# A change to a kernel

A Trainium2 kernel in raw Bass. Each change is traced through the code before it is run; then its result is given, and at the end why.

## The inputs

From the reference program:

~~~python
D_MODEL = 1024
BATCH = 1
SEQ = 512
DEPTH = 1
GRID_W = 64
CTX_LEN = 256
MIX_WIDTH = D_MODEL
RWKV_WIDTH = MIX_WIDTH // 2
HEAD_SIZE = 64
RWKV_HEADS = RWKV_WIDTH // HEAD_SIZE
FNET_WIDTH = MIX_WIDTH - RWKV_WIDTH
FNET_GROUPS = 8
FNET_GROUP_W = FNET_WIDTH // FNET_GROUPS
DECAY_LORA = 64
ICLR_LORA = 64
GATE_LORA = 128
N_DIR = 2
SHIFT_WIDTH = 3 * RWKV_WIDTH + N_DIR * (DECAY_LORA + ICLR_LORA + GATE_LORA)
IN_WIDTH = SHIFT_WIDTH + FNET_WIDTH
N_EXPERTS = 32
TOP_K = 4
D_FF = D_MODEL
SWIGLU_LIMIT = 7.0
SWIGLU_ALPHA = 1.702
EXPERT_BLOCK = 128
DEEPNORM_ALPHA = (2.0 * DEPTH) ** 0.25
DEEPNORM_BETA = (8.0 * DEPTH) ** -0.25
LN_EPS = 1e-5
GN_EPS = 64e-5
DEPTH_2 = 2
HEAD_DIM = 64
Q_BLOCK = 128
ROPE_THETA = 10000.0
EPS = 1e-6
NSA_HEADS = 8
NSA_KV_GROUPS = 2
NSA_CMP_LEN = 32
NSA_CMP_STRIDE = 16
NSA_CMP_HIDDEN = 128
NSA_SEL_LEN = 64
NSA_SEL_TOPK = 16
NSA_WINDOW = 512
FORCE_SCORE = 1e9
NSA_WIDTH = NSA_HEADS * HEAD_DIM
NSA_KV_WIDTH = NSA_KV_GROUPS * HEAD_DIM
def setup_inputs(seed=0):
    out = dict(first_inputs(seed))
    for name, value in second_inputs(seed + 1).items():
        if name != "x":
            out[name + "_2"] = value
    return out
def setup_inputs(seed=0):
    import zlib
    import numpy as np
    out = dict(_drawn_inputs(seed))
    spreads = {}
    factors = {'c_ctx': 2.88,
     'b_ada': 3.591,
     'w2_decay': 8.0,
     'a0': 3.39,
     'a2_iclr': 3.948,
     'r_k': 7.457,
     'k_k': 5.135,
     'k_a': 5.708,
     'gn_g': 8.0,
     'gn_b': 8.0,
     'b_fno': 8.0,
     'b_router': 8.0,
     'b1': 8.0,
     'b2': 8.0,
     'norm_g_2': 3.075,
     'mem_norm_g_2': 8.0,
     'nsa_q_norm_2': 8.0,
     'nsa_k_norm_2': 8.0,
     'cmp_pe_k_2': 8.0,
     'cmp_pe_v_2': 4.24,
     'fox_q_norm_2': 8.0,
     'fox_k_norm_2': 8.0,
     'mem_q_norm_2': 8.0,
     'mem_k_norm_2': 8.0}
    for name, (base, spread) in spreads.items():
        noise = np.random.default_rng([zlib.crc32(name.encode()), seed]).standard_normal(out[name].shape)
        drawn = base * np.exp(spread * noise) if base else spread * noise
        out[name] = __import__('jax').numpy.asarray(drawn.astype(out[name].dtype))
    for name, factor in factors.items():
        out[name] = (out[name] * factor).astype(out[name].dtype)
    return out
~~~

## The kernel

This version passes the check below. Parts that the changes do not touch are left out, as marked.

~~~python
from contextlib import ExitStack, contextmanager
import numpy as np
import concourse.bass as bass
from concourse import mybir
F32 = mybir.dt.float32
F32R = mybir.dt.float32r
I32 = mybir.dt.int32
U32 = mybir.dt.uint32
ALU = mybir.AluOpType
ACT = mybir.ActivationFunctionType
AX_X = mybir.AxisListType.X
P = 128
D = 1024
KD = D // P
SEQ = 512
CTX = 256
TT = SEQ // P
ALLT = SEQ + CTX
TA = ALLT // P
# ... lines 20 to 22 left out
HS = 64
SHIFT = 2048
FN = 512
E = 32
TOPK = 4
CH = 64
NCH = ALLT // CH
LATCH = SEQ // CH
# ... lines 31 to 38 left out
LAYERS = 2
# ... lines 40 to 42 left out
ROW_PLACE = ((0, 0), (0, 512), (0, 1024), (0, 1536), (0, 2048), (1, 0), (1, 288))
SILU_PIECES = ((1304, 1816), (3360, 3872), (4384, 4896))
NCMP = 31
RING = 20
# ... lines 47 to 50 left out
MAXB = 64
CTX_TILES = range(4, 14)
def constants():
    p = np.arange(P)[:, None]
    f = np.arange(P)[None, :]
    same = (p // CH) == (f // CH)
    small = {
        "ident": p == f,
        "upto": p <= f,
        "before": p < f,
        "ones": np.ones((P, P)),
        "iota": np.broadcast_to(f, (P, P)),
        "causal": np.where(f <= p, 0.0, NEG),
# ... lines 64 to 72 stand in the diff
    mixing = {
        "headones": same,
        "dirs": np.concatenate([lane < step, lane <= step, lane > step, lane >= step], 1),
        "restart": np.broadcast_to(np.arange(ALLT) % CH != 0, (P, ALLT)),
        "eye2": lane == step,
        "row0": np.broadcast_to(p % 32 == 0, (P, P)),
    }
    for b in (1, 2, 4, 8, 16, 32):
        pair = (lane // (2 * b)) == (step // (2 * b))
        low = pair & ((lane // b) % 2 == 1) & ((step // b) % 2 == 0)
# ... lines 83 to 109 left out
    def pack(tables):
        at, where, parts = 0, {}, []
# ... lines 112 to 128 left out
def stage(nc, *names):
    keep = ExitStack()
    sems = [keep.enter_context(nc.semaphore(f"{n}_{LEFT['turn']}")) for n in names]
# ... lines 132 to 143 left out
def bc(ap, axis, n):
    ap = ap.unsqueeze(axis)
    shape = list(ap.shape)
    shape[axis] = n
    return ap.to_broadcast(shape)
def turn(nc, bank, ident, groups):
    with stage(nc, "turned", "evac_v", "evac_a") as (block, turned, evac_v, evac_a):
# ... lines 151 to 161 left out
        def copies(eng, g):
            dst = groups[g][1]
            return dst, bank[g % 4][0:dst.shape[0], 0:dst.size() // dst.shape[0]]
        @block.vector
        def _(dve):
            for g in range(0, len(groups), 2):
                dve.wait_ge(turned, g + 1)
                dst, src = copies(dve, g)
                dve.tensor_copy(dst, src if dst.ndim == 2 else src.rearrange("p (a b) -> p a b", a=dst.shape[1])).then_inc(evac_v, 1)
        @block.scalar
        def _(act):
            for g in range(1, len(groups), 2):
                act.wait_ge(turned, g + 1)
                dst, src = copies(act, g)
                act.activation(dst, src if dst.ndim == 2 else src.rearrange("p (a b) -> p a b", a=dst.shape[1]), ACT.Copy).then_inc(evac_a, 1)
def front(nc, A, ps, T, Q, ring, first_weights, H, spill):
    S = T["s"]
    nq = 4
    ada_names = [f"ada_in{i}" for i in range(len(ring))]
    with stage(nc, *ada_names, "lat_in", "ctx_in", "tab_in", "col_in", "ln_in", "c_in", "w_first", "sig_ready", "wide_ready", "prod", "part_out",
               "cols", "mapped", "sel_ready", "var_ready", "root_ready", "scaled", "turned", "turned_out", "normed", "spilled", "hi_done", "lo_done",
               "dve_step", "pool_step") as sems:
# ... lines 184 to 188 left out
        mv = Q["stats"][:, 0:2 * TA].rearrange("p (t s) -> p t s", s=2)
# ... lines 190 to 280 left out
            dve.tensor_reduce(Q["sel"][:, :], S("ident").rearrange("p (j q) -> p q j", q=32)[:, 0:2, :], AX_X, ALU.add).then_inc(sel_ready, 1)
# ... lines 282 to 286 left out
                dve.tensor_tensor(x[:, t, :], x[:, t, :], Q["bias"][:, :], ALU.add).then_inc(normed, 1)
# ... lines 288 to 307 left out
            def strips(n):
                pe.wait_ge(ada_in[n], 16)
                for k in range(KD):
                    j = k % 4
                    last = pe.matmul(ps[32 * j:32 * j + 32, n, :], T["cpad"][:, k, :], ring[n][:, k, :], start=(k < 4), stop=(k >= 4))
                last.then_inc(prod, 1)
            def turn_rows(g):
                t, h = groups[g]
                pe.wait_ge(scaled, t + 1)
                if g >= 3:
                    pe.wait_ge(turned_out, g - 2)
                for i in range(4):
                    at = (4 * h + i) * P
                    last = pe.transpose(ps[:, T_BANKS[g % 3], i * P:(i + 1) * P], x[:, t, at:at + P], S("ident"))
                last.then_inc(turned, 1)
# ... lines 323 to 364 left out
        mu_in, mu_ready, lat, ctx, padded, kept, dve_step, padded_used, shift_done, squashed, w_hi, w_lo, wf_zeroed, tab_in, par_in, mix_in = sems[1 + nb:]
# ... lines 366 to 493 left out
    for part in range(2):
# ... lines 495 to 497 left out
        mm = pe.matmul(ps[:, bank, m * 256:(m + 1) * 256], rows[:, k, m * P:(m + 1) * P], weights[:, k, :, :].rearrange("p s d -> p (s d)"),
                       start=(k == 0), stop=(k == KD - 1))
    return mm
def keep_head(sp, kvrows, made, l, c, kept):
    for part in range(2):
        sp.dma_start(kvrows[l, part].rearrange("(m p) (h d) -> p m h d", p=P, h=4)[:, :, c, :], made[:, :, part * P:(part + 1) * P]).then_inc(kept, 16)
def rwkv_prepare(nc, A, ps, T, W, c, memt, kvrows, kv1_in):
    S = T["s"]
# ... lines 506 to 536 left out
            def turn_rows(g):
                src, _, ts = groups[g]
                if g >= 4:
                    pe.wait_ge(turned_out, g - 3)
                for i, t in enumerate(range(ts.start, ts.stop)):
                    last = pe.transpose(ps[:, T_BANKS[g % 4], i * P:(i + 1) * P], src(t), S("ident"))
                last.then_inc(turned, 1)
# ... lines 544 to 643 left out
                dve.scalar_tensor_tensor(out=W["arow"][:, d, 0:2 * TT, 1, :], in0=chunked[0], scalar=par[:, 4 + d:5 + d],
                                         in1=chunked[1], op0=ALU.mult, op1=ALU.mult).then_inc(rk_ready, 1)
# ... lines 646 to 659 left out
                dve.tensor_tensor(W["kt"][:, d, :], W["kd"][:, d, :], W["lw"][:, d, :], ALU.mult).then_inc(rows_ready, 1)
# ... lines 661 to 676 left out
    S = T["s"]
# ... lines 678 to 684 left out
    halves = [slice(0, HS), slice(HS, P)]
# ... lines 686 to 951 left out
    S = T["s"]
    order = [[LATCH + i for i in range(NCH - LATCH)] + list(range(LATCH)),
             [NCH - 1 - i for i in range(NCH - LATCH)] + [LATCH - 1 - i for i in range(LATCH)]]
    halves = [slice(0, HS), slice(HS, P)]
# ... lines 956 to 1002 left out
                pool.tensor_tensor(W["part"][0:1, q, :], W["part"][0:1, q, :], W["adab"][:, q * 512:(q + 1) * 512], ALU.add).then_inc(part_full, 1)
# ... lines 1004 to 1103 left out
def fourier(nc, A, ps, T, B, Y, memt):
    F = T["b"]
    halves = SEQ // 2
    with stage(nc, "folded", "folded_out", "chan", "chan_out", "pos", "pos_out", "mem_in", "mg_in", "mt", "mt_out", "mean_in", "root", "memt_kept",
# ... lines 1108 to 1143 left out
        def _(pe):
# ... lines 1145 to 1158 left out
            def turn_rows(g):
                for k in range(2):
                    for m in range(2):
                        at = (2 * g + k) * P
                        last = pe.transpose(ps[:, 2 + g % 2, (2 * k + m) * P:(2 * k + m + 1) * P], Y["mem"][:, m, at:at + P], T["s"]("ident"))
                last.then_inc(mt, 1)
# ... lines 1165 to 1192 left out
def mix_out(nc, A, ps, T, spill, H, K, N, kvrows, mods, mods_kept):
    S = T["s"]
    with stage(nc, "w_in0", "w_in1", "w_in2", "w_in3", "x_in", "gate_in", "mod_in", "row_hi", "row_lo", "hi_done", "lo_done", "prod", "dve_step", "pool_step",
               "kv_in", "kv_mean", "kv_root") as sems:
        block, w_in, (x_in, gate_in, mod_in, row_hi, row_lo, hi_done, lo_done, prod, dve_step, pool_step, kv_in, kv_mean, kv_root) = sems[0], sems[1:5], sems[5:]
# ... lines 1198 to 1219 left out
            done(pool.tensor_tensor(N["both"][:, :], N["bias"][:, :], N["scale"][:, :], ALU.mult))
            done(pool.tensor_tensor(N["shift"][:, :], N["shift"][:, :], N["both"][:, :], ALU.add))
            done(pool.tensor_tensor(N["scale"][:, :], N["scale"][:, :], N["gain"][:, :], ALU.mult))
# ... lines 1223 to 1239 left out
        def _(act):
# ... lines 1241 to 1246 left out
            act.activation(N["kr"][:, :], N["kr"][:, :], ACT.Sqrt).then_inc(kv_root, 1)
        @block.vector
        def _(dve):
            done = Chain(dve, dve_step)
            for j in range(4):
                at = slice(2 * j, 2 * j + 2)
                dve.wait_ge(row_hi, j + 1)
                dve.tensor_tensor(H["lo"][:, at, :], T["mixT"][:, at, :], H["hi"][:, at, :].bitcast(F32), ALU.subtract).then_inc(row_lo, 1)
            for q in range(4):
                dve.wait_ge(hi_done, q + 1)
                dve.tensor_tensor(K["lo"][q][:, :, :], K["raw"][q][:, :, :], K["hi"][q][:, :, :].bitcast(F32), ALU.subtract).then_inc(lo_done, 1)
            heads = N["kvr"][:, :, :].rearrange("p a (h s) -> p (a h) s", s=P)
            sq = N["hT"][:, 0:4, :].rearrange("p a (h s) -> p (a h) s", s=P)
            dve.wait_ge(kv_in, 32 * LAYERS)
# ... lines 1261 to 1266 left out
            for l in range(LAYERS):
                done(dve.tensor_tensor(heads[:, 8 * l:8 * l + 8, :], heads[:, 8 * l:8 * l + 8, :], bc(N["mkg"][:, l, :], 1, 8), ALU.mult))
            dve.wait_ge(gate_in, 16)
            dve.wait_ge(x_in, 16)
            for n in range(2):
                cut = slice(n * 512, (n + 1) * 512)
                for m in range(TT):
                    dve.wait_ge(prod, TT * n + m + 1)
# ... lines 1275 to 1292 stand in the diff
            sp.dma_start(R["br"][:, :], A["b_router"]).then_inc(in_, 16)
            for g in range(EARLY):
                sp.dma_start(M["raw"][:, (g + LATE_SLOTS) % RING, :, :], piece_source(A, g // 12, g % 12)).then_inc(raw_in[g], 16)
            for t in range(TT):
                sp.wait_ge(kept, t + 1)
                sp.dma_start(spill[:, t * D:(t + 1) * D], x[:, t, :]).then_inc(saved, 16)
            for g in range(EARLY, SPENT):
                if g == EARLY:
                    sp.wait_ge(kt, 2 * LAYERS)
                if g == EARLY + 1:
                    sp.wait_ge(saved, 16 * TT)
                if g == EARLY + 3:
                    sp.wait_ge(logit, 1)
                if g == EARLY + 6:
                    sp.wait_ge(h_ready, TT)
                sp.dma_start(M["raw"][:, (g + LATE_SLOTS) % RING, :, :], piece_source(A, g // 12, g % 12)).then_inc(raw_in[g], 16)
        @block.gpsimd
        def _(pool):
# ... lines 1311 to 1321 stand in the diff
                pe.wait_ge(h_ready, t + 1)
                if t >= 2:
                    pe.wait_ge(ht_out, t - 1)
# ... lines 1325 to 1335 stand in the diff
                    for m in range(2):
                        at = (2 * (i % 2) + j) * P
                        mm = pe.transpose(ps[:, 4 + i, (2 * j + m) * P:(2 * j + m + 1) * P], N["kvr"][:, 2 * (i // 2) + m, at:at + P], S("ident"))
                mm.then_inc(kt, 1)
            turn_rows(0)
# ... lines 1341 to 1395 stand in the diff
        def _(dve):
            done = Chain(dve, dve_step)
            for t in range(TT):
                done(dve.bn_aggr(mv[:, t, :], six[:, t, :, :]))
            dve.tensor_scalar(mv[:, :, 1], mv[:, :, 1], LN_EPS, None, ALU.add).then_inc(var_ready, 1)
            dve.wait_ge(root_ready, 1)
            done(dve.reciprocal(mv[:, :, 1], mv[:, :, 1]))
            dve.scalar_tensor_tensor(out=N["minus"][:, :], in0=mv[:, :, 0], scalar=-1.0, in1=mv[:, :, 1], op0=ALU.mult, op1=ALU.mult).then_inc(scaled, 1)
            for t in range(TT):
                dve.wait_ge(normed, t + 1)
# ... lines 1406 to 1417 stand in the diff
            dve.wait_ge(dve_step, done.n)
            done(dve.tensor_copy(R["i4f"][:, :, :], R["i8"][:, :, 0:TOPK]))
            eq = R["eq"][:, :, :].rearrange("p (t k) e -> p t k e", k=TOPK)
            by_expert = R["eq"][:, :, :].rearrange("p (t k) e -> p t e k", k=TOPK)
            part = R["part"][:, :, :].rearrange("p (t k) e -> p t k e", k=TOPK)
            part_by = R["part"][:, :, :].rearrange("p (t k) e -> p t e k", k=TOPK)
# ... lines 1424 to 1477 stand in the diff
    if s < 8:
        return w1[:, 2 * (s % 4):2 * (s % 4) + 2, (s // 4) * D:(s // 4 + 1) * D]
    return w2[:, 2 * (s - 8):2 * (s - 8) + 2, :]
def experts(nc, A, ps, T, R, M, raw_in, stored, cleared, gathered, rows_in, rows_out):
    S = T["s"]
    NP, NS, EU = 12, RING, RING // int(np.gcd(RING, 12))
    HT = 64
# ... lines 1485 to 1487 left out
    with stage(nc, "used", "indexed", "bias_in", "ready", "spread", "turned", "x_out", "summed", "biased", "mixed", "sig", "acted", "at", "at_out",
               "y_out", "written") as (
            block, used, indexed, bias_in, ready, spread, turned, x_out, summed, biased, mixed, sig, acted, at, at_out, y_out, written):
        def counter(eng, name, first=0):
            r = eng.alloc_register(name)
            eng.reg_mov(r, first)
            return r, lambda top=MAXB - 1: eng.snap(r, min_val=first, max_val=top)
# ... lines 1495 to 1499 left out
        def _(sp):
            r, now = counter(sp, "sp_blocks")
            def reload(e, j, count):
                sp.reg_add(r, r, blocks_of(sp, e))
                w = now(MAXB)
                for s in range(count):
                    slot, ahead = (NP * j + s) % NS, NS + s
# ... lines 1507 to 1509 left out
                    sp.dma_start(M["raw"][:, (slot + LATE_SLOTS) % RING, :, :], piece_source(A, source, ahead % NP)).then_inc(raw_in[slot], 16)
            sp.wait_ge(gathered, 16)
            for g in range(SPENT, NS):
                sp.dma_start(M["raw"][:, (g + LATE_SLOTS) % RING, :, :], piece_source(A, g // NP, g % NP)).then_inc(raw_in[g], 16)
# ... lines 1514 to 1517 left out
            for e in range(whole * EU, E):
                left = E * NP - NS - NP * e
                if left > 0:
                    reload(e, e % EU, min(NP, left))
        @block.gpsimd
        def _(pool):
            r, now = counter(pool, "pool_blocks")
            def gather(w):
# ... lines 1526 to 1534 stand in the diff
                first_bias = A["b1"][0, mine].rearrange("(p h n) -> h p n", p=2, h=2)
                for part in range(2):
                    pool.dma_start(M["biasrow"][32 * part:P:64, :].rearrange("h (p n) -> h p n", p=2), first_bias).then_inc(bias_in, 16)
                with pool.Fori(0, blocks_of(pool, e)) as _:
                    w = now(MAXB - 2)
                    gather(w + 1)
                    pool.reg_add(r, r, 1)
        @block.tensor
        def _(pe):
# ... lines 1544 to 1547 left out
            def turn_rows(w):
                pe.wait_ge(gathered, w * 16 + 16)
                for k in range(KD // 2):
                    mm = pe.transpose(ps[:, TURNED, k * P:(k + 1) * P], M["xrow"][:, k * P:(k + 1) * P], S("ident"))
                mm.then_inc(turned, 1)
            def expert(i, j):
                e = i * EU + j
                with pe.Fori(0, blocks_of(pe, e)) as _:
                    w = now()
                    def piece(s):
                        slot, turn_no = (NP * j + s) % NS, (NP * j + s) // NS
                        pe.wait_ge(raw_in[slot], i * (16 * EU * NP // NS) + (16 * turn_no + 16))
# ... lines 1560 to 1606 left out
        def _(act):
# ... lines 1608 to 1611 left out
            def rows_turned(w):
                act.wait_ge(turned, w + 2)
                act.activation(M["xT"][:, :, :].rearrange("p (b k) s -> p k b s", b=2), ps[:, TURNED, :].rearrange("p (k b s) -> p k b s", k=4, b=2), ACT.Copy).then_inc(x_out, 1)
# ... lines 1615 to 1617 left out
            with act.Fori(0, E) as e:
                with act.Fori(0, blocks_of(act, e)) as _:
# ... lines 1620 to 1623 left out
                    def act_out(p):
                        act.wait_ge(at, 2 * w + p + 1)
                        src = ps[:, ROWS_T, 2 * p * P:2 * (p + 1) * P].rearrange("p (i h s) -> p i h s", i=2, h=2)
                        dst = M["aT"][:, 4 * p:4 * p + 4, :].rearrange("p (h i) s -> p i h s", h=2)
# ... lines 1628 to 1642 left out
        def _(dve):
            r, now = counter(dve, "dve_blocks")
            dve.memset(M["biasrow"][:, :], 0.0).then_inc(spread, 1)
            with dve.Fori(0, E) as e:
# ... lines 1647 to 1650 left out
                with dve.Fori(0, blocks_of(dve, e)) as _:
                    w = now()
                    def swiglu(p):
                        dve.wait_ge(used, w * NP + NP + 4 * p + 4)
                        u, gl, li = M["gl"][:, p, :], M["gl"][:, p, 0:512:2], M["gl"][:, p, 1:512:2]
                        dve.tensor_tensor(u, ps[:, WIDE[p], :], M["bias"][:, p * 512:(p + 1) * 512], ALU.add).then_inc(summed, 1)
# ... lines 1657 to 1664 left out
                        dve.tensor_tensor(M["arow"][:, p, :], li, M["arow"][:, p, :], ALU.mult).then_inc(acted, 1)
# ... lines 1666 to 1669 left out
    S = T["s"]
# ... lines 1671 to 1698 left out
        mv = G["stats"][:, 0:2 * TT].rearrange("p (t s) -> p t s", s=2)
# ... lines 1700 to 1725 left out
                done(dve.tensor_tensor(x[:, t, :], x[:, t, :], G["bias"][:, :], ALU.add))
# ... lines 1727 to 1734 left out
    S = T["s"]
# ... lines 1736 to 1744 left out
    place = [(Z["za"], Z["zb"])[i][:, :, a:a + width[n]] for n, (i, a) in enumerate(ROW_PLACE)]
    normed = [(place[n][:, :, a:b].rearrange("p t (h s) -> p t h s", s=size), gains, size) for n, a, b, gains, size in (
        (0, 0, 512, [(0, 8, L["qg"][:, :])], HS), (1, 256, 512, [(0, 2, L["kg"][:, 1, :]), (2, 2, L["kg"][:, 2, :])], HS),
        (2, 0, 512, [(0, 8, L["fqg"][:, :])], HS), (3, 0, 512, [(0, 8, L["fkg"][:, :])], HS), (4, 0, 512, [(0, 4, L["mqg"][:, :])], P))]
    turned = [place[0].rearrange("p t (h s) -> p t h s", s=HS), place[1][:, :, 128:512].rearrange("p t (h s) -> p t h s", s=HS)]
    count = parts * len(pieces)
# ... lines 1751 to 1753 left out
        block, raw_in, rest = sems[0], sems[1:1 + nr], sems[1 + nr:]
        hi_done, lo_done, used, prod, prod_out, sig, silu_out, mean_in, root, dve_step = rest[:10]
        gain_in, rest_in, sums, row_mean, row_root, h_ready, h_turned, row_hi, row_lo = rest[10:]
# ... lines 1757 to 1946 left out
    S = T["s"]
# ... lines 1948 to 2122 left out
                    dve.tensor_tensor(Z["blk"][:, i, at, 0:NCMP], v[:, :, half:NCMP + half], bc(Z["peT"][:, i, at], 2, NCMP), ALU.add).then_inc(blk, 1)
# ... lines 2124 to 2176 left out
def attention(nc, ps, T, Z, units, outs, loads=(), moves=()):
    S = T["s"]
# ... lines 2179 to 2291 left out
    S = T["s"]
# ... lines 2293 to 2380 left out
    count = 3 * len(jobs)
    every = count + 4
# ... lines 2383 to 2387 left out
        block, raw_in, rest = sems[0], sems[1:1 + nr], sems[1 + nr:]
        (hi_done, lo_done, used, gates, branch, sg, mul, o_hi, o_lo, summed, u_turned, u_hi, u_lo, out_used, out_prod, out_added, dve_step) = rest
# ... lines 2390 to 2590 left out
def program(nc, A, out):
    spill = nc.dram_tensor("kept_rows", (P, 4096), F32).ap()
    mods = nc.dram_tensor("late_modulation", (1, 4096), F32).ap()
    rows_in = nc.dram_tensor("expert_in", (SEQ, D), F32).ap()
# ... lines 2595 to 2597 left out
    kmt = nc.dram_tensor("memory_k", (LAYERS, P, 4, CTX), F32).ap()
    with ExitStack() as top:
        def sb(ctx, name, shape, dt=F32):
            return ctx.enter_context(nc.sbuf_tensor(name, shape, dt))
        top.enter_context(nc.allow_non_contiguous_dma(reason="vectors of a few thousand elements, channel by partition"))
        psum = top.enter_context(nc.psum_tensor("ps", [P, 8, 512], F32))
        ps = psum[:, :, :]
        bank = [psum[:, i, :] for i in range(8)]
        T = {}
# ... lines 2607 to 2612 left out
        gathered = top.enter_context(nc.semaphore("rows_gathered"))
# ... lines 2614 to 2620 left out
        ident = T["s"]("ident")
        N = {"stats": sb(top, "stats1", [P, 96]), "minus": sb(top, "minus1", [P, TT])}
        at = RING_AT + (LATE_SLOTS + EARLY) * 8192
        for n, shape in {"kvr": [P, 2 * LAYERS, 512], "x1": [P, TT, D], "hT": [P, KD, SEQ], "gain": [P, D], "bias": [P, D], "scale": [P, D], "shift": [P, D]}.items():
            N[n] = nc.alloc_sbuf_tensor_at("mid_" + n, shape, F32, offset=at)
            at += 4 * int(np.prod(shape[1:]))
        with ExitStack() as mix:
# ... lines 2628 to 2631 left out
            with ExitStack() as mt:
# ... lines 2633 to 2641 left out
                with ExitStack() as ft:
# ... lines 2643 to 2651 left out
                    with ExitStack() as one:
# ... lines 2653 to 2659 left out
                        with ExitStack() as s:
                            Q = {n: sb(s, "fr_" + n, shape) for n, shape in {
# ... lines 2662 to 2725 left out
                mix_out(nc, A, ps, T, spill, H, K, N, kvrows, mods, mods_kept)
        x = sb(top, "x", [P, TT, D])
        raw_in = [top.enter_context(nc.semaphore(f"raw_in{i}")) for i in range(RING)]
        stored = top.enter_context(nc.semaphore("rows_stored"))
        with ExitStack() as route:
            T["g4"] = sb(route, "g4", [P, TT, TOPK])
            T["slot"] = sb(route, "row_slot", [P, TT * TOPK], U32)
            T["gT"] = sb(route, "gT", [E, SEQ])
# ... lines 2734 to 2752 stand in the diff
                    M["index"] = sb(s, "ex_index", [P, 1], U32)
                    experts(nc, A, ps, T, R, M, raw_in, stored, cleared, gathered, rows_in, rows_out)
            with ExitStack() as s:
                G = {n: sb(s, "c_" + n, shape) for n, shape in {"row": [P, TT * TOPK, D], "weight": [P, TT * TOPK, P], "gate": [P, D], "gain": [P, D], "bias": [P, D], "b2": [E, D],
                                                                "stats": [P, 96]}.items()}
                combine(nc, A, ps, T, x, G, spill, rows, rows_out, mods)
        T["mask"] = sb(top, "mask", [P, 2, P], F32R)
        T["headrow"] = sb(top, "headrow", [P, 8], F32R)
        with stage(nc, "copied") as (block, copied):
            @block.vector
            def _(dve):
                dve.tensor_copy(T["mask"][:, 0, :], ident).then_inc(copied, 1)
# ... lines 2765 to 2772 left out
        for sem in [gathered, kv0_in, kv1_in, ada_in, mods_kept, stored, cleared] + raw_in + rows:
            nc.gpsimd.sem_clear(sem)
        settle_stages(nc)
def layer(nc, A, ps, bank, T, x, l, sb, kvrows, kmt):
    S = T["s"]
    ident = S("ident")
    with ExitStack() as lay:
# ... lines 2780 to 2785 left out
        with ExitStack() as zs:
# ... lines 2787 to 2792 left out
            with ExitStack() as s:
                X = {n: sb(s, "in_" + n, shape) for n, shape in {"h": [P, TT, D], "ng": [P, D], "tmp": [P, D]}.items()}
# ... lines 2795 to 2813 left out
            kmT = late[:, 0:1024].rearrange("p (h t) -> p h t", h=4)
            vm = late[:, 1024:2048].rearrange("p (m n) -> p m n", m=2)
            halves = [a.rearrange("p a b -> p (a b)").rearrange("p (l h) -> p l h", h=P) for a in (oT[:, 0:4, :], Z["fkT"][:, :, :])]
# ... lines 2817 to 2856 left out
            with ExitStack() as nsa:
# ... lines 2858 to 2874 left out
                gates = Z["gate"][:, :, :].rearrange("p t (g r b) -> p t r b g", g=2, b=3)
# ... lines 2876 to 2924 left out
~~~

## The check

Each version is built for the chip and then run in the instruction-level simulator with its race detector on. The run must end, and the outputs must be finite and agree with the reference within bounds. A version can fail by a data race, a semaphore race, a deadlock, NaN or inf, wrong values, a read of memory that it has not written, or a refusal by the build. The simulator fills memory that was never written with NaN and refuses most reads of bytes that still belong to an earlier tile.

## Change 1, to the kernel above

~~~diff
--- before.py
+++ after.py
@@ -64,9 +64,9 @@
         "edges": np.broadcast_to(64.0 * np.arange(1, 9)[None, :], (P, 8)),
         "token": P * np.arange(TT)[None, :] + p,
         "headrow": (p % 32) == np.arange(8)[None, :],
-        "halves": (p // 64) == (f // 64),
         "eye32": (p % E) == np.arange(E)[None, :],
-        "tie": np.broadcast_to(np.arange(E)[None, :] / 64.0, (P, E)),
+        "tie": np.broadcast_to((np.arange(E) / 64.0 - 8192.0 * (np.arange(E) == 0) - 4096.0 * (np.arange(E) == 1))[None, :], (P, E)),
+        "tiecol": p / 64.0 - 8192.0 * (p == 0) - 4096.0 * (p == 1),
         "turn": np.broadcast_to(np.concatenate([[0, 1], 2 + (19 * np.arange(1, E - 1)) % (E - 2)])[None, :], (P, E)),
     }
     lane, step = p % CH, np.arange(CH)[None, :]
@@ -1275,18 +1275,20 @@
                     done(dve.tensor_tensor(N["gated"][:, m % 2, :], ps[:, 4 * n + m, :], N["g1"][:, cut], ALU.mult))
                     done(dve.scalar_tensor_tensor(out=x[:, m, cut], in0=x[:, m, cut], scalar=ALPHA, in1=N["gated"][:, m % 2, :], op0=ALU.mult, op1=ALU.add))
                     done(dve.bn_stats(six[:, m, n, :], x[:, m, cut]))
-def settle(nc, A, ps, T, R, M, N, spill, rows_in, raw_in, stored, kmt):
+def settle(nc, A, ps, T, R, M, N, spill, rows_in, raw_in, stored, kmt, gathered):
     S = T["s"]
     JK = TT * TOPK
+    STRIPS, SMALLS, RANKS, COUNTS, LIST = (4, 6, 7, 4), 5, 1, 6, 7
     x, h = N["x1"], N["hrow"]
     mv = N["stats"][:, 0:2 * TT].rearrange("p (t s) -> p t s", s=2)
     six = N["stats"][:, 16:16 + 12 * TT].rearrange("p (t h s) -> p t h s", h=2, s=6)
+    number = S("token")[0:E, 0:1]
     with stage(nc, "var_ready", "root_ready", "scaled", "normed", "taken", "h_ready", "kept", "saved", "turned", "ht_out", "pool_step",
-               "in_", "logit", "logit_out", "top", "e4", "sel", "gated", "rank", "gt_turned", "gt_out", "listed", "list_prod", "dve_step",
-               "kt", "kt_out", "kt_saved") as (
+               "in_", "strip", "strip_out", "logit", "logit_out", "top", "e4", "sel", "gated", "counted", "rank", "gt_turned", "gt_out", "placed", "ordered",
+               "begun", "firsts", "listed", "list_prod", "list_out", "dve_step", "kt", "kt_out", "kt_saved") as (
             block, var_ready, root_ready, scaled, normed, taken, h_ready, kept, saved, turned, ht_out, pool_step,
-            in_, logit, logit_out, top, e4, sel, gated, rank, gt_turned, gt_out, listed, list_prod, dve_step,
-            kt, kt_out, kt_saved):
+            in_, strip, strip_out, logit, logit_out, top, e4, sel, gated, counted, rank, gt_turned, gt_out, placed, ordered,
+            begun, firsts, listed, list_prod, list_out, dve_step, kt, kt_out, kt_saved):
         @block.sync
         def _(sp):
             sp.dma_start(R["wr"][:, :, :], A["w_router"][0].rearrange("(k p) e -> p k e", p=P)).then_inc(in_, 16)
@@ -1311,11 +1313,14 @@
             done = Chain(pool, pool_step)
             done(pool.memset(M["none"][:, :], 0))
             done(pool.memset(M["yrow"][:, :], 0.0))
-            pool.wait_ge(h_ready, TT)
             for t in range(TT):
+                pool.wait_ge(h_ready, t + 1)
                 done(pool.tensor_tensor(x[:, t, :], x[:, t, :], N["gain"][:, :], ALU.mult))
                 pool.tensor_tensor(x[:, t, :], x[:, t, :], N["bias"][:, :], ALU.add).then_inc(kept, 1)
                 pool.wait_ge(kept, t + 1)
+            pool.wait_ge(stored, 16 * TT)
+            pool.wait_ge(list_out, 2)
+            pool.indirect_dma_start(M["xrow"][:, :], None, rows_in.rearrange("t (h d) -> (t h) d", h=2), bass.IndirectOffsetOnAxis(ap=R["list"][:, 0:1], axis=0)).then_inc(gathered, 16)
         @block.tensor
         def _(pe):
             def turn_rows(t):
@@ -1325,11 +1330,19 @@
                 for k in range(KD):
                     mm = pe.transpose(ps[:, 2 * (t % 2) + k // 4, (k % 4) * P:(k % 4) * P + P], h[:, t, k * P:(k + 1) * P], S("ident"))
                 mm.then_inc(turned, 1)
+            def strips(t):
+                pe.wait_ge(ht_out, t + 1)
+                if t == 3:
+                    pe.wait_ge(strip_out, 1)
+                for k in range(KD):
+                    s = k % 4
+                    mm = pe.matmul(ps[E * s:E * s + E, STRIPS[t], t * P:(t + 1) * P], R["wr"][:, k, :], N["hT"][:, k, t * P:(t + 1) * P],
+                                   start=(k < 4), stop=(k >= 4))
+                mm.then_inc(strip, 1)
             def logits(t):
-                pe.wait_ge(ht_out, t + 1)
-                o = ps[:, 4, t * E:(t + 1) * E]
-                for k in range(KD):
-                    pe.matmul(o, N["hT"][:, k, t * P:(t + 1) * P], R["wr"][:, k, :], start=(k == 0), stop=False)
+                pe.wait_ge(strip_out, t + 1)
+                o = ps[:, SMALLS, t * E:(t + 1) * E]
+                pe.matmul(o, R["strip"][:, t * P:(t + 1) * P], S("eye32"), start=True, stop=False)
                 return pe.matmul(o, T["onerow"][:, :], R["br"][:, :], start=False, stop=True)
             for i in range(2 * LAYERS):
                 for j in range(2):
@@ -1341,55 +1354,77 @@
             turn_rows(1)
             pe.wait_ge(in_, 32)
             pe.wait_ge(kt_out, 2 * LAYERS)
+            strips(0)
+            turn_rows(2)
+            strips(1)
             logits(0)
-            turn_rows(2)
+            turn_rows(3)
+            strips(2)
             logits(1)
-            turn_rows(3)
+            strips(3)
             logits(2)
             logits(3).then_inc(logit, 1)
             pe.wait_ge(sel, 1)
+            for tt in range(TT):
+                pe.matmul(ps[0:E, COUNTS, E:E + 1], R["sel"][:, tt, :], S("ones")[:, 0:1], start=(tt == 0), stop=(tt == TT - 1))
+            for tt in range(TT):
+                last = pe.matmul(ps[:, COUNTS, 0:E], S("ones"), R["sel"][:, tt, :], start=(tt == 0), stop=(tt == TT - 1))
+            last.then_inc(counted, 1)
             every = R["sel"][:, :, :].rearrange("p t e -> p (t e)")
-            pe.matmul(ps[:, 5, 0:TT * E], S("before"), every, start=True, stop=False)
+            mm = pe.matmul(ps[:, RANKS, 0:TT * E], S("before"), every, start=True, stop=False)
             for t2 in range(TT - 1):
                 later = TT - 1 - t2
-                pe.matmul(ps[:, 5, (t2 + 1) * E:TT * E].rearrange("p (t e) -> p t e", e=E), S("ones"), bc(R["sel"][:, t2, :], 1, later),
-                          start=False, stop=(t2 == TT - 2))
-            for tt in range(TT):
-                last = pe.matmul(ps[:, 5, P:P + E], S("ones"), R["sel"][:, tt, :], start=(tt == 0), stop=(tt == TT - 1))
-            last.then_inc(rank, 1)
+                mm = pe.matmul(ps[:, RANKS, (t2 + 1) * E:TT * E].rearrange("p (t e) -> p t e", e=E), S("ones"), bc(R["sel"][:, t2, :], 1, later),
+                               start=False, stop=(t2 == TT - 2))
+            mm.then_inc(rank, 1)
+            pe.wait_ge(placed, 1)
+            pe.matmul(ps[:, SMALLS, P:P + E], R["blocks"][0:E, :].to_broadcast([E, P]), R["place"][0:E, :], start=True, stop=True)
+            pe.matmul(ps[:, SMALLS, P + E:P + 2 * E], number.to_broadcast([E, P]), R["place"][0:E, :], start=True, stop=True).then_inc(ordered, 1)
+            pe.wait_ge(begun, 1)
+            pe.matmul(ps[:, SMALLS, P + 2 * E:P + 3 * E], R["first"][0:E, :].to_broadcast([E, P]), S("eye32")[0:E, :], start=True, stop=True).then_inc(firsts, 1)
+            pe.wait_ge(listed, 2)
+            for j in range(JK):
+                last = pe.matmul(ps[0:64, LIST, 0:MAXB], R["who"][:, j, :], R["where"][:, j, :], start=(j == 0), stop=(j == JK - 1))
+            last.then_inc(list_prod, 1)
             pe.wait_ge(gated, 1)
             for tt in range(TT):
-                last = pe.transpose(ps[0:E, 6, tt * P:(tt + 1) * P], R["gates"][:, tt, :], S("ident"))
+                last = pe.transpose(ps[0:E, 0, tt * P:(tt + 1) * P], R["gates"][:, tt, :], S("ident"))
             last.then_inc(gt_turned, 1)
-            pe.wait_ge(listed, 1)
-            for j in range(JK):
-                for lanes in (slice(0, 64), slice(64, P)):
-                    last = pe.matmul(ps[lanes, 7, 0:MAXB], R["who"][:, j, :], R["where"][:, j, :], start=(j == 0), stop=(j == JK - 1))
-            last.then_inc(list_prod, 1)
         @block.scalar
         def _(act):
-            act.wait_ge(var_ready, 1)
-            act.activation(mv[:, :, 1], mv[:, :, 1], ACT.Sqrt).then_inc(root_ready, 1)
-            for i in range(2 * LAYERS):
-                act.wait_ge(kt, i + 1)
-                act.activation(N["kmT"][:, i * 512:(i + 1) * 512], ps[:, 4 + i, :], ACT.Copy).then_inc(kt_out, 1)
-            act.wait_ge(scaled, 1)
-            for t in range(TT):
-                act.activation(x[:, t, :], x[:, t, :], ACT.Identity, scale=mv[:, t, 1:2], bias=N["minus"][:, t:t + 1]).then_inc(normed, 1)
-            for t in range(TT):
+            def rows_turned(t):
                 act.wait_ge(turned, t + 1)
                 act.activation(N["hT"][:, :, t * P:(t + 1) * P], ps[:, 2 * (t % 2):2 * (t % 2) + 2, :].rearrange("p b (k s) -> p (b k) s", s=P),
                                ACT.Copy).then_inc(ht_out, 1)
                 act.dma_start(rows_in[t * P:(t + 1) * P, :], h[:, t, :]).then_inc(stored, 16)
+            def strips_out(t):
+                act.wait_ge(strip, t + 1)
+                act.activation(R["strip"][:, t * P:(t + 1) * P], ps[:, STRIPS[t], t * P:(t + 1) * P], ACT.Copy).then_inc(strip_out, 1)
+            act.wait_ge(var_ready, 1)
+            act.activation(mv[:, :, 1], mv[:, :, 1], ACT.Sqrt).then_inc(root_ready, 1)
+            act.wait_ge(scaled, 1)
+            for t in range(TT):
+                act.activation(x[:, t, :], x[:, t, :], ACT.Identity, scale=mv[:, t, 1:2], bias=N["minus"][:, t:t + 1]).then_inc(normed, 1)
+            for i in range(2 * LAYERS):
+                act.wait_ge(kt, i + 1)
+                act.activation(N["kmT"][:, i * 512:(i + 1) * 512], ps[:, 4 + i, :], ACT.Copy).then_inc(kt_out, 1)
+            rows_turned(0)
+            rows_turned(1)
+            strips_out(0)
+            rows_turned(2)
+            strips_out(1)
+            rows_turned(3)
+            strips_out(2)
+            strips_out(3)
+            act.wait_ge(logit, 1)
+            act.activation(R["lg"][:, :, :], ps[:, SMALLS, 0:TT * E].rearrange("p (t e) -> p t e", e=E), ACT.Copy).then_inc(logit_out, 1)
             act.wait_ge(kt_out, 2 * LAYERS)
             for l in range(LAYERS):
                 act.dma_start(kmt[l].rearrange("p h t -> p (h t)"), N["kmT"][:, l * 1024:(l + 1) * 1024]).then_inc(kt_saved, 16)
-            act.wait_ge(logit, 1)
-            act.activation(R["lg"][:, :, :], ps[:, 4, 0:TT * E].rearrange("p (t e) -> p t e", e=E), ACT.Copy).then_inc(logit_out, 1)
             act.wait_ge(top, 1)
             act.activation(T["g4"][:, :, :], T["g4"][:, :, :], ACT.Exp).then_inc(e4, 1)
             act.wait_ge(gt_turned, 1)
-            act.activation(T["gT"][:, :], ps[0:E, 6, :], ACT.Copy).then_inc(gt_out, 1)
+            act.activation(T["gT"][:, :], ps[0:E, 0, :], ACT.Copy).then_inc(gt_out, 1)
             act.wait_ge(gt_out, 1)
             act.wait_ge(kt_saved, 16 * LAYERS)
         @block.vector
@@ -1406,12 +1441,12 @@
                 dve.tensor_tensor(h[:, t, :], x[:, t, :], N["scale"][:, :], ALU.mult).then_inc(taken, 1)
                 dve.wait_ge(taken, t + 1)
                 dve.tensor_tensor(h[:, t, :], h[:, t, :], N["shift"][:, :], ALU.add).then_inc(h_ready, 1)
+            done(dve.memset(R["over"][0:E, 8:9], 1.0))
             dve.wait_ge(logit_out, 1)
             for tt in range(TT):
                 dve.max(R["m8"][:, tt, :], R["lg"][:, tt, :]).then_inc(dve_step, 1)
             done.n += TT
             dve.wait_ge(dve_step, done.n)
-            dve.tensor_tensor(T["g4"][:, :, :], R["m8"][:, :, 0:TOPK], bc(R["m8"][:, :, 0], 2, TOPK), ALU.subtract).then_inc(top, 1)
             for tt in range(TT):
                 dve.max_index(R["i8"][:, tt, :], R["m8"][:, tt, :], R["lg"][:, tt, :]).then_inc(dve_step, 1)
             done.n += TT
@@ -1424,54 +1459,54 @@
             i4 = R["i4f"][:, :, :].rearrange("p t k -> p (t k)")
             done(dve.tensor_tensor(R["eq"][:, :, :], bc(S("iota")[:, 0:E], 1, JK), bc(i4, 2, E), ALU.is_equal))
             dve.tensor_reduce(R["sel"][:, :, :], by_expert, AX_X, ALU.add).then_inc(sel, 1)
+            dve.tensor_tensor(T["g4"][:, :, :], R["m8"][:, :, 0:TOPK], bc(R["m8"][:, :, 0], 2, TOPK), ALU.subtract).then_inc(top, 1)
+            count, key = R["count"][0:E, :], R["key"][0:E, :]
+            across, place = R["across"][0:E, :], R["place"][0:E, :]
+            dve.wait_ge(counted, 1)
+            done(dve.tensor_copy(count, ps[0:E, COUNTS, E:E + 1]))
+            done(dve.tensor_tensor(key, count, S("tiecol")[0:E, :], ALU.add))
+            done(dve.tensor_tensor(across, ps[0:E, COUNTS, 0:E], S("tie")[0:E, :], ALU.add))
+            done(dve.tensor_scalar(across, across, key, None, ALU.is_lt))
+            done(dve.tensor_reduce(key, across, AX_X, ALU.add))
+            done(dve.tensor_scalar(place, S("turn")[0:E, :], key, None, ALU.is_equal))
+            done(dve.tensor_scalar(R["over"][0:E, 0:8], S("edges")[0:E, :], count, None, ALU.is_lt))
+            dve.tensor_reduce(R["blocks"][0:E, :], R["over"][0:E, :], AX_X, ALU.add).then_inc(placed, 1)
             dve.wait_ge(e4, 1)
             done(dve.tensor_reduce(R["sum4"][:, :], T["g4"][:, :, :], AX_X, ALU.add))
             done(dve.reciprocal(R["sum4"][:, :], R["sum4"][:, :]))
+            dve.wait_ge(ordered, 1)
+            done(dve.tensor_copy(R["nblk"][:, :], ps[:, SMALLS, P:P + E]))
+            done(dve.tensor_tensor_scan(R["start"][:, :], S("ones")[:, 0:E], R["nblk"][:, :], 0.0, ALU.mult, ALU.add))
+            done(dve.tensor_tensor(R["start"][:, :], R["start"][:, :], R["nblk"][:, :], ALU.subtract))
+            done(dve.tensor_tensor(across, place, R["start"][0:E, :], ALU.mult))
+            dve.tensor_reduce(R["first"][0:E, :], across, AX_X, ALU.add).then_inc(begun, 1)
             done(dve.tensor_tensor(T["g4"][:, :, :], T["g4"][:, :, :], bc(R["sum4"][:, :], 2, TOPK), ALU.mult))
+            dve.wait_ge(rank, 1)
+            done(dve.tensor_copy(R["place_of"][:, :, :], ps[:, RANKS, 0:TT * E].rearrange("p (t e) -> p t e", e=E)))
+            dve.wait_ge(firsts, 1)
+            done(dve.scalar_tensor_tensor(out=R["place_of"][:, :, :], in0=bc(ps[:, SMALLS, P + 2 * E:P + 3 * E], 1, TT), scalar=64.0, in1=R["place_of"][:, :, :],
+                                          op0=ALU.mult, op1=ALU.add))
+            done(dve.tensor_tensor(part, eq, bc(R["place_of"][:, :, :], 2, TOPK), ALU.mult))
+            done(dve.tensor_reduce(R["row"][:, :], R["part"][:, :, :], AX_X, ALU.add))
+            done(dve.tensor_copy(T["slot"][:, :], R["row"][:, :]))
+            dve.tensor_scalar(R["cut"][:, 0, :], T["slot"][:, :], 63, None, ALU.bitwise_and).then_inc(dve_step, 1)
+            dve.tensor_scalar(R["cut"][:, 1, :], T["slot"][:, :], 6, None, ALU.logical_shift_right).then_inc(dve_step, 1)
+            done.n += 2
+            dve.wait_ge(dve_step, done.n)
+            done(dve.tensor_copy(R["cutf"][:, :, :], R["cut"][:, :, :]))
+            done(dve.tensor_tensor(R["who"][:, :, :], bc(S("iota")[:, 0:64], 1, JK), bc(R["cutf"][:, 0, :], 2, 64), ALU.is_equal))
+            who = R["who"][:, :, :].rearrange("p (t k) s -> p t (k s)", k=TOPK)
+            dve.tensor_tensor(who, who, bc(S("token"), 2, TOPK * 64), ALU.mult).then_inc(listed, 1)
+            dve.tensor_tensor(R["where"][:, :, :], bc(S("iota")[:, 0:MAXB], 1, JK), bc(R["cutf"][:, 1, :], 2, MAXB), ALU.is_equal).then_inc(listed, 1)
             g4 = T["g4"][:, :, :].rearrange("p t k -> p (t k)")
             done(dve.tensor_tensor(R["part"][:, :, :], R["eq"][:, :, :], bc(g4, 2, E), ALU.mult))
             dve.tensor_reduce(R["gates"][:, :, :], part_by, AX_X, ALU.add).then_inc(gated, 1)
-            dve.wait_ge(gated, 1)
-            dve.wait_ge(rank, 1)
-            rk = ps[:, 5, 0:TT * E].rearrange("p (t e) -> p t e", e=E)
-            cnt = ps[:, 5, P:P + E]
-            done(dve.tensor_tensor(R["over"][:, :, :], bc(cnt, 2, 8), bc(S("edges"), 1, E), ALU.is_gt))
-            done(dve.tensor_reduce(R["nblk"][:, :], R["over"][:, :, :], AX_X, ALU.add))
-            done(dve.tensor_scalar(R["nblk"][:, :], R["nblk"][:, :], 1.0, None, ALU.add))
-            place, pairs, key = R["place"][:, :, :], R["pairs"][:, :, :], R["key"][:, :]
-            done(dve.tensor_tensor(key, cnt, S("tie"), ALU.add))
-            done(dve.memset(key[:, 0:1], -2.0))
-            done(dve.memset(key[:, 1:2], -1.0))
-            done(dve.tensor_tensor(pairs, bc(key, 2, E), bc(key, 1, E), ALU.is_gt))
-            done(dve.tensor_reduce(key, pairs, AX_X, ALU.add))
-            done(dve.tensor_tensor(place, bc(S("turn"), 2, E), bc(key, 1, E), ALU.is_equal))
-            done(dve.tensor_tensor(pairs, place, bc(R["nblk"][:, :], 1, E), ALU.mult))
-            done(dve.tensor_reduce(R["nblk"][:, :], pairs, AX_X, ALU.add))
-            done(dve.tensor_tensor_scan(key, S("ones")[:, 0:E], R["nblk"][:, :], 0.0, ALU.mult, ALU.add))
-            done(dve.tensor_tensor(key, key, R["nblk"][:, :], ALU.subtract))
-            done(dve.tensor_tensor(pairs, place.rearrange("p j e -> p e j"), bc(key, 1, E), ALU.mult))
-            done(dve.tensor_reduce(R["first"][:, :], pairs, AX_X, ALU.add))
-            def chosen(dst, per_token_expert):
-                done(dve.tensor_tensor(part, eq, per_token_expert, ALU.mult))
-                done(dve.tensor_reduce(dst, R["part"][:, :, :], AX_X, ALU.add))
-            chosen(R["rank"][:, :], bc(rk, 2, TOPK))
-            chosen(R["blk"][:, :], bc(bc(R["first"][:, :], 1, TOPK), 1, TT))
-            done(dve.scalar_tensor_tensor(out=R["row"][:, :], in0=R["blk"][:, :], scalar=64.0, in1=R["rank"][:, :], op0=ALU.mult, op1=ALU.add))
-            done(dve.tensor_copy(T["slot"][:, :], R["row"][:, :]))
-            done(dve.tensor_tensor(R["over"][:, 0:JK, :], bc(R["rank"][:, :], 2, 8), bc(S("edges"), 1, JK), ALU.is_ge))
-            done(dve.tensor_reduce(R["low"][:, :], R["over"][:, 0:JK, :], AX_X, ALU.add))
-            done(dve.tensor_tensor(R["blk"][:, :], R["blk"][:, :], R["low"][:, :], ALU.add))
-            done(dve.scalar_tensor_tensor(out=R["low"][:, :], in0=R["low"][:, :], scalar=-64.0, in1=R["rank"][:, :], op0=ALU.mult, op1=ALU.add))
-            done(dve.tensor_tensor(R["who"][:, :, :], bc(S("iota")[:, 0:64], 1, JK), bc(R["low"][:, :], 2, 64), ALU.is_equal))
-            who = R["who"][:, :, :].rearrange("p (t k) s -> p t (k s)", k=TOPK)
-            done(dve.tensor_tensor(who, who, bc(S("token"), 2, TOPK * 64), ALU.mult))
-            dve.tensor_tensor(R["where"][:, :, :], bc(S("iota")[:, 0:MAXB], 1, JK), bc(R["blk"][:, :], 2, MAXB), ALU.is_equal).then_inc(listed, 1)
             done(dve.tensor_copy(R["nblki"][:, :], R["nblk"][:, :]))
-            done(dve.tensor_tensor(pairs, place, bc(S("iota")[:, 0:E], 1, E), ALU.mult))
-            done(dve.tensor_reduce(key, pairs, AX_X, ALU.add))
-            done(dve.tensor_copy(R["order"][:, :], key))
+            done(dve.tensor_copy(R["order"][:, :], ps[:, SMALLS, P + E:P + 2 * E]))
             dve.wait_ge(list_prod, 1)
-            done(dve.tensor_scalar(R["list"][:, :], ps[:, 7, 0:MAXB], 2.0, S("halves")[:, 64:65], ALU.mult, ALU.add))
+            dve.tensor_scalar(R["list"][0:64, :], ps[0:64, LIST, 0:MAXB], 2.0, None, ALU.mult).then_inc(list_out, 1)
+            dve.tensor_scalar(R["list"][64:P, :], ps[0:64, LIST, 0:MAXB], 2.0, 1.0, ALU.mult, ALU.add).then_inc(list_out, 1)
+            dve.wait_ge(list_out, 2)
 def piece_source(A, e, s):
     w1 = A["w1"][0, e].rearrange("(k p) n -> p k n", p=P)
     w2 = A["w2"][0, e].rearrange("(k p) n -> p k n", p=P)
@@ -1526,9 +1561,8 @@
                 pool.wait_ge(turned, w + 1)
                 pool.tensor_tensor(M["index"][:, :], R["list"][:, bass.ds(w, 1)], M["none"][:, :], ALU.add).then_inc(indexed, 1)
                 pool.wait_ge(stored, 16 * TT)
-                pool.wait_ge(indexed, w + 1)
+                pool.wait_ge(indexed, w)
                 pool.indirect_dma_start(M["xrow"][:, :], None, rows_in.rearrange("t (h d) -> (t h) d", h=2), bass.IndirectOffsetOnAxis(ap=M["index"][:, :], axis=0)).then_inc(gathered, 16)
-            gather(0)
             with pool.Fori(0, E) as e:
                 mine = expert_at(pool, e)
                 pool.wait_ge(spread, e + 1)
@@ -2734,19 +2768,22 @@
             with ExitStack() as moe:
                 R = {"nblki": sb(moe, "nblki", [P, E], I32), "order": sb(moe, "order", [P, E], I32), "list": sb(moe, "list", [P, MAXB], U32)}
                 M = {"raw": nc.alloc_sbuf_tensor_at("raw", [P, RING, 2, D], F32, offset=RING_AT), "bias": sb(moe, "ex_bias", [P, D]),
-                     "none": sb(moe, "ex_none", [P, 1], U32), "yrow": sb(moe, "ex_yrow", [P, 512])}
+                     "none": sb(moe, "ex_none", [P, 1], U32), "yrow": sb(moe, "ex_yrow", [P, 512]),
+                     "xrow": sb(moe, "ex_xrow", [P, 512])}
                 with ExitStack() as s:
                     N["hrow"] = x
                     N["kmT"] = sb(s, "st_kmT", [P, LAYERS * 1024])
                     for n, shape in {"wr": [P, KD, E], "br": [1, E], "lg": [P, TT, E], "m8": [P, TT, 8], "i4f": [P, TT, TOPK], "sum4": [P, TT],
-                                     "sel": [P, TT, E], "gates": [P, TT, E], "eq": [P, TT * TOPK, E], "part": [P, TT * TOPK, E],
-                                     "where": [P, TT * TOPK, MAXB], "first": [P, E], "key": [P, E], "place": [P, E, E], "pairs": [P, E, E], "row": [P, TT * TOPK], "rank": [P, TT * TOPK], "blk": [P, TT * TOPK], "low": [P, TT * TOPK], "over": [P, E, 8], "nblk": [P, E],
-                                     "who": [P, TT * TOPK, 64]}.items():
+                                     "sel": [P, TT, E], "gates": [P, TT, E], "eq": [P, TT * TOPK, E], "part": [P, TT * TOPK, E], "strip": [P, SEQ],
+                                     "where": [P, TT * TOPK, MAXB], "who": [P, TT * TOPK, 64], "first": [P, 1], "key": [P, 1], "count": [P, 1], "blocks": [P, 1],
+                                     "across": [P, E], "place": [P, E], "over": [P, 9], "nblk": [P, E], "start": [P, E], "place_of": [P, TT, E],
+                                     "row": [P, TT * TOPK], "cutf": [P, 2, TT * TOPK]}.items():
                         R[n] = sb(s, "rt_" + n, shape)
+                    R["cut"] = sb(s, "rt_cut", [P, 2, TT * TOPK], U32)
                     R["i8"] = sb(s, "rt_i8", [P, TT, 8], U32)
-                    settle(nc, A, ps, T, R, M, N, spill, rows_in, raw_in, stored, kmt)
+                    settle(nc, A, ps, T, R, M, N, spill, rows_in, raw_in, stored, kmt, gathered)
                 with ExitStack() as s:
-                    for n, shape in {"arow": [P, 2, 256], "gl": [P, 2, 512], "xrow": [P, 512], "xT": [P, KD, 64], "aT": [P, KD, 64]}.items():
+                    for n, shape in {"arow": [P, 2, 256], "gl": [P, 2, 512], "xT": [P, KD, 64], "aT": [P, KD, 64]}.items():
                         M[n] = sb(s, "ex_" + n, shape)
                     M["biasrow"] = sb(s, "ex_biasrow", [P, D])
                     M["one"] = sb(s, "ex_one", [P, 1])
~~~

### Trace

1. Hunks in order.
- Constants: `halves` dropped; `tie` gets -8192/-4096 on experts 0/1; new column `tiecol`.
- `settle` header: argument `gathered`; banks `STRIPS`=(4,6,7,4), `SMALLS`=5, `RANKS`=1, `COUNTS`=6, `LIST`=7; new semaphores; `number`.
- Pool: `h_ready` wait per tile; first gather into `M["xrow"]` moved here, behind `stored`, `list_out`.
- PE: `strips(t)` in four column tiles; `logits` folds them through `eye32`; counts, ranks, ordering and list matmuls; gate transposes to bank 0.
- ACT: `kt_out` copies after `normed`; `strips_out`; `lg` read from bank 5.
- DVE: routing rewritten on 32 partitions; `top` moved; `list` written in two halves.
- `experts`: `gather(0)` removed; `indexed` wait becomes `w`.
- Allocation: `xrow` moves to the `moe` scope; `place`, `pairs`, `over` shrink; `strip`, `cut` added.

2. `halves`. The other printed uses are local variables, not `S("halves")`. The one table read is removed in the same diff.

3. Pool on `x[:, t]`. `h_ready` = t+1 follows DVE's wait on `taken` t+1, which the read of `x[:, t]` increments. ACT's write of `x[:, t]` precedes `normed` t+1. Closed.

4. PSUM writers in PE issue order. The Trainium skill (PSUM — Partial Sum Buffer) states that matmuls start and complete in program order. After `pe.wait_ge(kt_out, 4)` frees banks 4 to 7:
- `strips(0)`: bank 4, columns 0:128.
- `turn_rows(2)`: banks 0 and 1, after `ht_out` 1.
- `strips(1)`: bank 6, columns 128:256.
- `logits(0)`: bank 5, columns 0:32.
- `turn_rows(3)`: banks 2 and 3.
- `strips(2)`: bank 7; then `logits(1)`.
- `strips(3)`: bank 4, columns 384:512; then `logits(2)`, `logits(3)`.

Can `strips(3)` meet ACT's read of bank 4? `if t == 3: pe.wait_ge(strip_out, 1)` closes it. Bank 5 is read by ACT only after `logit` 1, carried by the last matmul.

5. Start flags in `strips`. k=0..3 start quadrants 0..3; k=4..7 add into the same quadrant. A start clears bits only in the quadrants it writes, so the four groups stay independent. `eye32[p,e]` = (p%32==e) sums the four strips: `o` = strip.T @ eye32, shape [128,32]. In `logits` each start is followed directly by its bias matmul, so no other group is open.

6. Deadlock over the new ACT order? ACT runs Sqrt, four `normed`, four `kt_out` (the `kt` transposes head PE's stream), then `rows_turned(0)`, `(1)`, `strips_out(0)`, and so on.
- `strips(0)` needs `ht_out` 1, from `rows_turned(0)`.
- `logits(0)` needs `strip_out` 1; ACT's `strips_out(0)` needs only `strip` 1.
- `strips(2)` needs `ht_out` 3, from `rows_turned(2)`, which needs `turned` 3, issued earlier.
- `strips(3)` needs `ht_out` 4; ACT reaches `rows_turned(3)` after `strips_out(1)`, whose `strip` 2 is earlier.

No cycle appears.

7. The moved `kmt` store keeps `act.wait_ge(kt_out, 2 * LAYERS)` before it and the `kt_saved` wait at the end.

8. Bank 6 counts. PE has waited on `strip_out` 4 in `logits(3)`, so banks 4, 6 and 7 are free. Column 32 on partitions 0:32 is a complete group over four `tt`. The next start clears its bits but not its data. DVE reads both after `counted` 1, and PE never writes bank 6 again. Bank 1 (`RANKS`) was last read by `rows_turned(2)`, covered by `ht_out` 4. Bank 0 likewise.

9. Bank 5, second use. The writes after `placed` follow ACT's `lg` read through `logit_out` → DVE → `placed`. DVE reads columns 128:160 after `ordered`, with a `done` wait. PE writes 192:224 after `begun`, which comes later on DVE. DVE reads 192:224 after `firsts`, and 160:192 later still; PE has no more writes there. No two engines overlap on the bank.

10. First writes.
- `over[0:E, 8:9]` is memset to 1 and `0:8` is written before the reduce.
- `place` is written with `done` before the `placed` reduce.
- `first[0:E]` is written by the `begun` reduce.
- `cut` has both halves written before the two `dve_step` increments are waited for.
- `list` has both partition halves written.
- `xrow` now outlives the `settle` scope.

11. Values.
- `key[e]` = count + e/64, lowered by 8192 or 4096 for experts 0 and 1. These sums are exact in fp32, and `tiecol` matches `tie` entry for entry.
- `across[e,e'] < key[e]` summed gives the rank, as the old `is_gt` did, with experts 0 and 1 at ranks 0 and 1.
- `place[e,j]` = (turn[j]==rank[e]). `blocks` = 1 + number of edges below count, as before.
- `nblk[j]` = Σe blocks·place, and `order[j]` = Σe e·place with `number` = p.
- `first[e]` = Σj place·start.
- `row` = 64·first + rank, so `row & 63` and `row >> 6` equal the old `low` and `blk`. For first=3 and rank=70: row 262, low 6, blk 4.
- `list` holds 2·token on partitions 0:64 and 2·token+1 on 64:128, matching the old `halves[:, 64]` term.

12. Same-engine DVE pairs without a wait. The Trainium skill (VectorE: DVE Perf Modes) warns that a same-engine read-after-write needs a semaphore. The definition of `Chain` is left out; each `done` is taken as increment plus wait.
- `top` overwrites `g4`, which is fresh; `m8` was waited for.
- The `placed` reduce writes `blocks`, which only PE reads.
- The `begun` reduce reads `across`, which is never rewritten afterwards.
- The two `listed` writers are read only by PE at `listed` 2, their full count.
- `part` is rewritten after its earlier reduce finished under `done`.
- The old `dve.wait_ge(gated, 1)` guarded a rewrite of `part` after the `gated` reduce; nothing writes `part` after it now.
- `cut` waits at `done.n`, the full count of both increments.

13. Operand legality. Each new DVE instruction has at most one PSUM tensor input. The `scalar_tensor_tensor` has one PSUM and one SBUF input. Paired SBUF inputs all start at partition 0. The write to `R["list"][64:P]` from `ps[0:64]` shifts by two whole quadrants with a single input; the Trainium skill treats differing input and output start quadrants as possible, and its refusal concerns paired SBUF inputs. Zero-step stationary operands such as `R["blocks"][0:E, :].to_broadcast([E, P])` have K=32 on partitions 0:32, matching their moving operands. The Trainium skill does not say whether a zero-step stationary is refused, so this stays a small open risk. Bitwise and shift run U32 to U32.

14. Semaphore counts in `experts`. `gathered` reaches 16 from the `settle` gather. `turn_rows(0)` waits for 0·16+16, and `sp.wait_ge(gathered, 16)` sees the same value. `gather(1)` waits on `turned` 2, increments `indexed` to 1 and waits for 1; `gather(5)` waits for 5. With `gather(0)` gone the counts agree. The overwrite of `M["index"]` in `gather(w)` follows `turned` w+1, which by `rows_turned` (`w + 2`) marks the transposes of block w-1, and those follow the previous gather's completion. The removed call also held a `turned` 1 wait; whatever that first increment guarded lies in lines left out.

15. The new gather reads `list[:, 0:1]` after `list_out` 2 and `rows_in` after `stored` 64. `xrow` has no earlier user. Space shrinks: about 9 KiB of `place`, `pairs` and `over` go, and about 5 KiB come in.

16. Weighing. No printed line gives a certain fault. The riskiest new access is the reuse of bank 4 by `strips(3)`, closed by `pe.wait_ge(strip_out, 1)`; next is the early gather, closed by `pool.wait_ge(list_out, 2)`. The remaining risks are a build refusal of the broadcast stationary operands or the partition shift, and a race in unseen lines. The forecast is a pass.

Verdict before the run: it passes the check (chance of passing: 72 in 100).

### Result

The version passed the check. It also gave the right result on a Trainium2 chip.

## Why change 1 passed

A near version failed with a data race:

~~~text
PsumBankConflict: PSUM bank conflict (core 0): PE WRITE(ps) and the earlier Activation READ(ps) both use PSUM bank 4, partitions 0-31, and nothing orders them: the earlier instruction is Activation instruction #450 and engine PE is only synchronized with Activation instructions through #448.
Prior Instruction I-8600 : ACT Activation wait:S[strip_0]>=1 out=[dt.float32@rt_strip_set:[[512, 128], [1, 128]]] in=[dt.float32@ps_set+2048:[[4096, 128], [1, 128]], 0, 1, 0] func=ActivationFunctionType.Copy  update:S[strip_out_0]++1
[cut]
~~~

From that version to this one (the hunks that bear on the fault; 2 others are left out):

~~~diff
--- before.py
+++ after.py
@@ -1279,5 +1279,5 @@
     S = T["s"]
     JK = TT * TOPK
-    STRIPS, SMALLS, COUNTS, LIST = 4, 5, 6, 7
+    STRIPS, SMALLS, RANKS, COUNTS, LIST = (4, 6, 7, 4), 5, 1, 6, 7
     x, h = N["x1"], N["hrow"]
     mv = N["stats"][:, 0:2 * TT].rearrange("p (t s) -> p t s", s=2)
@@ -1333,7 +1333,9 @@
             def strips(t):
                 pe.wait_ge(ht_out, t + 1)
+                if t == 3:
+                    pe.wait_ge(strip_out, 1)
                 for k in range(KD):
                     s = k % 4
-                    mm = pe.matmul(ps[E * s:E * s + E, STRIPS, t * P:(t + 1) * P], R["wr"][:, k, :], N["hT"][:, k, t * P:(t + 1) * P],
+                    mm = pe.matmul(ps[E * s:E * s + E, STRIPS[t], t * P:(t + 1) * P], R["wr"][:, k, :], N["hT"][:, k, t * P:(t + 1) * P],
                                    start=(k < 4), stop=(k >= 4))
                 mm.then_inc(strip, 1)
@@ -1398,5 +1400,5 @@
             def strips_out(t):
                 act.wait_ge(strip, t + 1)
-                act.activation(R["strip"][:, t * P:(t + 1) * P], ps[:, STRIPS, t * P:(t + 1) * P], ACT.Copy).then_inc(strip_out, 1)
+                act.activation(R["strip"][:, t * P:(t + 1) * P], ps[:, STRIPS[t], t * P:(t + 1) * P], ACT.Copy).then_inc(strip_out, 1)
             act.wait_ge(var_ready, 1)
             act.activation(mv[:, :, 1], mv[:, :, 1], ACT.Sqrt).then_inc(root_ready, 1)
~~~

The tightest place is the hand-over between PE's `strips(t)` and ACT's `strips_out(t)`. PE issues `strips(1)` behind only `pe.wait_ge(ht_out, t + 1)`, value 2, which says nothing of ACT's later copy of strip 0. The line that keeps it right is `STRIPS` = `(4, 6, 7, 4)`: strip 1 goes to bank 6 and strip 2 to bank 7, so neither touches bank 4. Strip 3 returns to bank 4 only after `strip_out` 1.

The deciding rule is in the Trainium skill (PSUM — Partial Sum Buffer): two engines must not use one bank and quadrant at once, even at disjoint columns. The message applies the same rule.

The near version had `STRIPS` = 4 for every tile. I-8600 waits for `strip` 1 and reads 128 columns at offset 2048 = 4 × 512, so it is `strips_out(0)`. The PE write is not printed; it is likely the first matmul of `strips(1)`, on partitions 0-31 and columns 128:256.

The added `if t == 3: pe.wait_ge(strip_out, 1)` repeats a wait that `logits(0)` has already made earlier on PE; a version without it is not run. The chip run gave the right result.

The trace in hindsight. Step 4 decided it by listing banks 4, 6, 7, 4, but it credited the wrong line. Steps 4 and 16 rest on the `t == 3` wait, which `logits(0)` and `logits(1)` already cover at `strip_out` 1 and 2. The exposed pair, `strips(1)` against `strips_out(0)`, was never tested; only bank 6 separates them. No step that bears on the verdict is factually false; step 1 says that `pairs` shrinks, but the diff removes it. The result settles step 13's doubts: the zero-step stationary operands and the write to `R["list"][64:P, :]` built and gave right values on the chip. Step 12 rested on the unprinted `Chain`, and step 14 on the unprinted first `turned` increment.

To carry over. When PE fills PSUM tile by tile and another engine copies each tile out, check every next PE write against the copy of each tile before it: it needs another bank or quadrant, or a wait that covers that copy, since different columns do not separate them. Check also whether an earlier wait on the same engine already covers the wait being credited.
